# A change to a kernel

A Trainium2 kernel in Tile. Each change is traced through the code before it is run; then its result is given, and at the end why.

## The inputs

From the reference program:

~~~python
D_MODEL = 2048
BATCH = 1
SEQ = 256
DEPTH = 1
BLOCK = 128
N_BRANCH = 4
BRANCH_W = D_MODEL // 4
A_HEADS = 4
A_HD = BRANCH_W // (2 * A_HEADS)
B_WIDTH = BRANCH_W
B_BLOCKS = 8
B_CONV = 4
B_C = 8.0
C_HEADS = 4
C_HD = BRANCH_W // C_HEADS
D_HEADS = 8
D_KV = 2
D_GROUP = D_HEADS // D_KV
D_HD = BRANCH_W // D_HEADS
WINDOW = 128
D_FF = -(-8 * D_MODEL // (3 * 256)) * 256
IN_SIZES = (
    2 * A_HEADS * A_HD, 2 * A_HEADS * A_HD, 2 * A_HEADS * A_HD,
    B_WIDTH, B_WIDTH,
    C_HEADS * C_HD, C_HEADS * C_HD, C_HEADS * C_HD, C_HEADS,
    D_HEADS * D_HD, D_KV * D_HD, D_KV * D_HD,
    N_BRANCH * D_MODEL,
)
IN_COLS = sum(IN_SIZES)
RMS_EPS = 1e-6
NEG_INF = -1e30
kernel_name = 'hybrid_gated_diff_rglru_fox_swa_block'
_drawn_inputs = setup_inputs
def setup_inputs(seed: int = 0) -> dict:
    key = jax.random.key(seed)
    ks = jax.random.split(key, 26)
    f32 = jnp.float32
    def nrm(k, shape, scale):
        return jax.random.normal(k, shape, f32) * scale
    bw = B_WIDTH // B_BLOCKS
    a8 = jax.random.uniform(ks[15], (DEPTH, B_WIDTH), f32, 0.9, 0.999)
    a0 = a8 ** (1.0 / B_C)
    return {
        'x': nrm(ks[0], (BATCH, SEQ, D_MODEL), 1.0),
        'norm_mix': 1.0 + nrm(ks[1], (DEPTH, D_MODEL), 0.02),
        'w_in': nrm(ks[2], (DEPTH, D_MODEL, IN_COLS), D_MODEL ** -0.5),
        'b_gate': nrm(ks[3], (DEPTH, N_BRANCH * D_MODEL), 0.02),
        'diff_lq1': nrm(ks[4], (DEPTH, A_HD), 0.1),
        'diff_lk1': nrm(ks[5], (DEPTH, A_HD), 0.1),
        'diff_lq2': nrm(ks[6], (DEPTH, A_HD), 0.1),
        'diff_lk2': nrm(ks[7], (DEPTH, A_HD), 0.1),
        'diff_subln': 1.0 + nrm(ks[8], (DEPTH, 2 * A_HD), 0.02),
        'lru_conv_w': nrm(ks[9], (DEPTH, B_CONV, B_WIDTH), B_CONV ** -0.5),
        'lru_conv_b': nrm(ks[10], (DEPTH, B_WIDTH), 0.02),
        'lru_wa': nrm(ks[11], (DEPTH, B_BLOCKS, bw, bw), bw ** -0.5),
        'lru_ba': nrm(ks[12], (DEPTH, B_WIDTH), 0.02),
        'lru_wx': nrm(ks[13], (DEPTH, B_BLOCKS, bw, bw), bw ** -0.5),
        'lru_bx': nrm(ks[14], (DEPTH, B_WIDTH), 0.02),
        'lru_lambda': jnp.log(a0) - jnp.log1p(-a0),
        'fox_b_f': 2.0 + nrm(ks[16], (DEPTH, C_HEADS), 0.5),
        'swa_sinks': nrm(ks[17], (DEPTH, D_HEADS), 0.5),
        'w_branch': nrm(ks[18], (DEPTH, N_BRANCH, BRANCH_W, D_MODEL), BRANCH_W ** -0.5),
        'w_out': nrm(ks[19], (DEPTH, D_MODEL, D_MODEL), D_MODEL ** -0.5),
        'norm_ffn': 1.0 + nrm(ks[20], (DEPTH, D_MODEL), 0.02),
        'w_ffn_gate': nrm(ks[21], (DEPTH, D_MODEL, D_FF), D_MODEL ** -0.5),
        'w_ffn_up': nrm(ks[22], (DEPTH, D_MODEL, D_FF), D_MODEL ** -0.5),
        'w_ffn_down': nrm(ks[23], (DEPTH, D_FF, D_MODEL), D_FF ** -0.5),
        'norm_final': 1.0 + nrm(ks[24], (D_MODEL,), 0.02),
    }
def setup_inputs(seed=0):
    import zlib
    import numpy as np
    out = dict(_drawn_inputs(seed))
    spreads = {}
    factors = {'norm_mix': 2.989,
     'b_gate': 8.0,
     'diff_lk1': 4.223,
     'diff_lq2': 4.431,
     'diff_subln': 19.555,
     'lru_ba': 22.145,
     'lru_bx': 46.198,
     'swa_sinks': 44.648,
     'norm_ffn': 4.325,
     'norm_final': 22.847,
     'lru_conv_b': 4.82}
    for name, (base, spread) in spreads.items():
        noise = np.random.default_rng([zlib.crc32(name.encode()), seed]).standard_normal(out[name].shape)
        drawn = base * np.exp(spread * noise) if base else spread * noise
        out[name] = jnp.asarray(drawn.astype(out[name].dtype))
    for name, factor in factors.items():
        out[name] = (out[name] * factor).astype(out[name].dtype)
    return out
~~~

## The kernel

This version passes the check below. Parts that the changes do not touch are left out, as marked.

~~~python
from contextlib import ExitStack
import concourse.bass as bass
import concourse.tile as tile
from concourse import mybir
from concourse.masks import make_identity
from concourse._compat import with_exitstack
F32 = mybir.dt.float32
F32R = mybir.dt.float32r
AF = mybir.ActivationFunctionType
ALU = mybir.AluOpType
AX = mybir.AxisListType
P = 128
S = 256
D = 2048
NKT = D // P
DFF = 5632
NFT = DFF // P
NEG = -1.0e30
EPS = 1.0e-6
LAM_INIT = 0.2
C_AQ, C_AK, C_AV, C_BX, C_BG, C_CQ, C_CK, C_CV, C_CF, C_GZ = (
    0, 512, 1024, 1536, 2048, 2560, 3072, 3584, 4096, 4868)
W_CF = 772
@with_exitstack
def hybrid_block_kernel(
    ctx: ExitStack,
    tc: tile.TileContext,
    x, norm_mix, w_in, b_gate, diff_lq1, diff_lk1, diff_lq2, diff_lk2, diff_subln,
# ... lines 29 to 31 left out
):
# ... lines 33 to 37 left out
    w_out = w_out[0]
    w_fg = w_ffn_gate[0]
    w_fu = w_ffn_up[0]
    w_fd = w_ffn_down[0]
    const = ctx.enter_context(tc.tile_pool(name="const", bufs=1))
    small = ctx.enter_context(tc.tile_pool(name="small", bufs=2))
    wp = ctx.enter_context(tc.tile_pool(name="wp", bufs=4))
    uv = ctx.enter_context(tc.tile_pool(name="uv", bufs=1))
    psa = ctx.enter_context(tc.tile_pool(name="psa", bufs=2, space=bass.MemoryType.PSUM))
    psb = ctx.enter_context(tc.tile_pool(name="psb", bufs=4, space=bass.MemoryType.PSUM))
    def act(o, i, f=AF.Copy, **kw):
        return nc.scalar.activation(o, i, f, **kw)
    def tt(o, a, b, op, eng=None):
        return (eng or nc.vector).tensor_tensor(out=o, in0=a, in1=b, op=op)
    def ts(o, a, s1, s2, op0, op1=None):
        if op1 is None:
            return nc.vector.tensor_scalar(out=o, in0=a, scalar1=s1, scalar2=None, op0=op0)
        return nc.vector.tensor_scalar(out=o, in0=a, scalar1=s1, scalar2=s2, op0=op0, op1=op1)
    def stt(o, a, s, b, op0, op1, **kw):
        return nc.vector.scalar_tensor_tensor(out=o, in0=a, scalar=s, in1=b, op0=op0, op1=op1, **kw)
    def bank():
        return psb.tile([P, 512], F32, tag="ps", name="ps")
    def rd(t):
        return t.bitcast(F32)
    ident = const.tile([P, P], F32, name="ident")
    pg = const.tile([NKT, P], F32, name="pg")
    nc.scalar.dma_start(pg, norm_mix[0].rearrange("(k p) -> k p", p=P))
    make_identity(nc, ident)
    mhalf = const.tile([P, 8], F32, name="mhalf")
    nc.vector.memset(mhalf, -0.5)
    warm = const.tile([P, 8], F32, name="warm")
    act(warm, mhalf, AF.Square)
    def rsqrt(o, ms, n, scale=None):
        t = ms if scale is None else small.tile([P, n], F32, tag=f"rq_t{n}", name="rq_t")
        y = small.tile([P, n], F32, tag=f"rq_y{n}", name="rq_y")
        z = small.tile([P, n], F32, tag=f"rq_z{n}", name="rq_z")
        if scale is not None:
            ts(t, ms, scale, EPS, ALU.mult, ALU.add)
        tt(y, t, mhalf[:, :n], ALU.pow, nc.gpsimd)
        tt(z, y, y, ALU.mult)
        tt(z, z, t, ALU.mult)
        ts(z, z, -0.5, 1.5, ALU.mult, ALU.add)
        tt(o, y, z, ALU.mult)
    def log1p_series(o, e, n):
        t = small.tile([P, n], F32, tag=f"lp_t{n}", name="lp_t")
        z2 = small.tile([P, n], F32, tag=f"lp_z{n}", name="lp_z2")
        acc = small.tile([P, n], F32, tag=f"lp_a{n}", name="lp_a")
        ts(t, e, 2.0, None, ALU.add)
        nc.vector.reciprocal(t, t)
        tt(t, t, e, ALU.mult)
        tt(z2, t, t, ALU.mult)
        ts(acc, z2, 2.0 / 17.0, 2.0 / 15.0, ALU.mult, ALU.add)
        for k in (13, 11, 9, 7, 5, 3, 1):
            tt(acc, acc, z2, ALU.mult)
            ts(acc, acc, 2.0 / k, None, ALU.add)
        tt(o, acc, t, ALU.mult)
    def wpiece(src, nk, n, pin=False):
        raw = wp.tile([P, nk, n], F32, tag="raw", name="raw", bufs=5)
        nc.sync.dma_start(raw, src.rearrange("(k p) n -> p k n", p=P))
        hi = wp.tile([P, nk, n], F32R, tag="whi", name="whi")
        lo = wp.tile([P, nk, n], F32R, tag="wlo", name="wlo")
        ins = (act(hi, raw), tt(lo, raw, rd(hi), ALU.subtract))
        if pin:
            for i in ins:
                tc.keep_in_program_order(i)
        return hi, lo
    def mm3(acc, xh, xl, kt, t, wh, wl, first, last, pin=False):
        a = xh[:, kt, t * P:(t + 1) * P]
        b = xl[:, kt, t * P:(t + 1) * P]
        for x_, w_, st, sp_ in ((a, wh, first, False), (a, wl, False, False), (b, wh, False, last)):
            m = nc.tensor.matmul(acc, x_, w_, start=st, stop=sp_)
            if pin:
                tc.keep_in_program_order(m)
    later = []
    parity = [0]
    def chunk(w, xh, xl, nkt, at=4, tail=0):
        parity[0] ^= 1
        accs = [psa.tile([P, 512], F32, tag=f"acc{parity[0]}", name="acc") for _ in range(2)]
        rest = []
        for k0 in range(0, nkt, 2):
            if k0 == at:
                while later:
                    later.pop(0)()
            hi, lo = wpiece(w[k0 * P:(k0 + 2) * P, :], 2, 512)
            for j in range(2):
                kt = k0 + j
                for t in range(2):
                    if t and kt >= nkt - tail:
                        rest.append((kt, hi[:, j, :], lo[:, j, :]))
                        continue
                    mm3(accs[t], xh, xl, kt, t, hi[:, j, :], lo[:, j, :], kt == 0, kt == nkt - 1,
                        pin=kt >= nkt - tail)
        for kt, h, lo in rest:
            mm3(accs[1], xh, xl, kt, 1, h, lo, kt == 0, kt == nkt - 1, pin=True)
        return accs
    def trans_bank(nat, c0, nblk):
        pt = bank()
        for i in range(nblk):
            for t in range(2):
                nc.tensor.transpose(pt[:, i * S + t * P:i * S + (t + 1) * P],
                                    nat[:, t, (c0 + i) * P:(c0 + i + 1) * P], ident)
        return pt
    def to_T(nat, th, tl, kt0, nblk=4, c0=0, gcol=None, pin=False):
        for i in range(0, nblk, 2):
            pt = trans_bank(nat, c0 + i, 2)
            if gcol is None:
                h = th[:, kt0 + i:kt0 + i + 2, :].rearrange("p a b -> p (a b)")
                lo = tl[:, kt0 + i:kt0 + i + 2, :].rearrange("p a b -> p (a b)")
                act(h, pt)
                tt(lo, pt, rd(h), ALU.subtract)
            else:
                for j in range(2):
                    g = gcol(i + j)
                    ins = (act(th[:, kt0 + i + j, :], pt[:, j * S:(j + 1) * S], scale=g),
                           stt(tl[:, kt0 + i + j, :], pt[:, j * S:(j + 1) * S], g,
                               rd(th[:, kt0 + i + j, :]), ALU.mult, ALU.subtract))
                    if pin:
                        for m in ins:
                            tc.keep_in_program_order(m)
    y12 = ExitStack()
    yp = y12.enter_context(tc.tile_pool(name="yp", bufs=1))
    gx = ExitStack()
    gp = gx.enter_context(tc.tile_pool(name="gp", bufs=2, side="right"))
    att = ExitStack()
    ap_ = att.enter_context(tc.tile_pool(name="attn", bufs=1, side="right"))
    uth = uv.tile([P, NKT, S], F32R, tag="th", name="uth")
    utl = uv.tile([P, NKT, S], F32R, tag="tl", name="utl")
    zb = const.tile([P, 512], mybir.dt.bfloat16, name="zb")
    nc.vector.memset(zb, 0.0)
    warm_ps = bank()
    def pe_warm(n):
        for _ in range(n):
            tc.keep_in_program_order(nc.tensor.matmul(warm_ps, zb[:, :P], zb, start=True, stop=True))
    pe_warm(6)
    ptg = bank()
    nc.tensor.transpose(ptg[:, :NKT], pg, ident[:NKT, :NKT])
    gmix = const.tile([P, NKT], F32, name="gmix")
    nc.vector.tensor_copy(gmix, ptg[:, :NKT])
    ss = small.tile([P, 2, 4], F32, name="ss")
    xq_tiles = []
    accd = [psa.tile([P, 512], F32, tag=f"acc{1 - i // 2}", name="acc") for i in range(4)]
    n1 = W_CF - 512
    def x_load(kt):
        if kt % 4 == 0:
            xq_tiles.append(gp.tile([P, 2, 512], F32, tag="gate" if kt % 8 else "mixed", name="xq"))
        c0 = kt % 4 * P
        nc.sync.dma_start(xq_tiles[-1][:, :, c0:c0 + S],
                          x[:, kt * P:(kt + 2) * P].rearrange("(t p) n -> p t n", p=P))
    def x_trans(kt):
        pt = trans_bank(xq_tiles[kt // 4], kt % 4, 1)[:, :S]
        g = gmix[:, kt:kt + 1]
        tc.keep_in_program_order(act(uth[:, kt, :], pt, scale=g))
        tc.keep_in_program_order(stt(utl[:, kt, :], pt, g, rd(uth[:, kt, :]), ALU.mult, ALU.subtract))
    x_load(0)
    x_trans(0)
    pe_warm(3)
    for kt in range(NKT):
        hi, lo = wpiece(w_in[kt * P:(kt + 1) * P, C_CF:C_CF + W_CF], 1, W_CF, pin=True)
        if kt == 1:
            x_load(2)
        elif kt % 2 == 0 and 2 <= kt < NKT - 2:
            x_load(kt + 2)
        if kt < NKT - 1:
            x_trans(kt + 1)
        for t in range(2):
            mm3(accd[t][:, :n1], uth, utl, kt, t, hi[:, 0, :n1], lo[:, 0, :n1], kt == 0, kt == NKT - 1)
        for t in range(2):
            mm3(accd[2 + t], uth, utl, kt, t, hi[:, 0, n1:], lo[:, 0, n1:], kt == 0, kt == NKT - 1)
        if kt % 4 in (1, 2):
            junk = ap_.tile([P, 512], F32, tag="junk", name="junk")
            q, t = kt // 4, kt % 4 - 1
            tc.keep_in_program_order(act(junk, xq_tiles[q][:, t, :], AF.Square, accum_out=ss[:, t, q:q + 1]))
    pr = ap_.tile([P, P], F32, name="pr")
    nc.gpsimd.memset(pr, 0.0)
# ... lines 212 to 218 left out
    ptp = bank()
    nc.tensor.transpose(ptp[:, :P], pr, ident)
    prm = const.tile([P, 64], F32, name="prm")
    nc.vector.tensor_copy(prm, ptp[:, :64])
    gffn = prm[:, 0:16]
    gsub = small.tile([P, 1], F32, name="gsub", bufs=1)
    ts(gsub, prm[:, 48:49], 1.0 - LAM_INIT, None, ALU.mult)
    wab = ap_.tile([P, 4, P], F32, name="wab")
    wxb = ap_.tile([P, 4, P], F32, name="wxb")
# ... lines 228 to 232 left out
    sinks = ap_.tile([P, 8], F32, name="sinks")
    nc.gpsimd.dma_start(sinks, swa_sinks[0].partition_broadcast(P))
    foxb = ap_.tile([P, 4], F32, name="foxb")
    nc.gpsimd.dma_start(foxb, fox_b_f[0].partition_broadcast(P))
    dl = ap_.tile([P, 4, 64], F32, name="dl")
    for i, v in enumerate((diff_lq1, diff_lq2, diff_lk1, diff_lk2)):
        nc.gpsimd.dma_start(dl[:, i, :], v[0].partition_broadcast(P))
    nba = ap_.tile([P, S], F32, name="nba")
    nc.gpsimd.iota(nba, pattern=[[1, S]], base=-P, channel_multiplier=-1,
                   allow_small_or_imprecise_dtypes=True)
    nc.gpsimd.affine_select(out=nba, in_=nba, pattern=[[-1, S]], compare_op=ALU.is_ge,
                            fill=NEG, base=P, channel_multiplier=1)
    nbd = ap_.tile([P, S], F32, name="nbd")
    nc.gpsimd.affine_select(out=nbd, in_=nba, pattern=[[1, S]], compare_op=ALU.is_ge,
                            fill=NEG, base=-1, channel_multiplier=-1)
    cmask = ap_.tile([P, S], F32, name="cmask")
# ... lines 249 to 251 left out
    tri = ap_.tile([P, S], F32, name="tri")
# ... lines 253 to 255 left out
    hmask = ap_.tile([P, 2], F32, name="hmask")
# ... lines 257 to 261 left out
    ms = small.tile([P, 2], F32, name="ms", bufs=1)
    nc.vector.tensor_reduce(out=ms, in_=ss, axis=AX.X, op=ALU.add)
    rstd = const.tile([P, 2], F32, name="rstd")
    rsqrt(rstd, ms, 2, 1.0 / D)
    rstd8 = const.tile([P, 2], F32, name="rstd8")
    ts(rstd8, rstd, 0.125, None, ALU.mult)
    rstdc = const.tile([P, 2], F32, name="rstdc")
    ts(rstdc, rstd, float(P) ** -0.5, None, ALU.mult)
    def evac_nat(accs, r, tag="nat"):
        t4 = ap_.tile([P, 2, 512], F32, tag=tag, name="nat4", bufs=3 if tag == "nat" else None)
        act(t4[:, 0, :], accs[0], scale=r[:, 0:1])
        ts(t4[:, 1, :], accs[1], r[:, 1:2], None, ALU.mult)
        return t4
    def t4tile(name):
        return ap_.tile([P, 4, S], F32, tag="t4", name=name, bufs=6)
    def qT_of(nat, name):
        qT = t4tile(name)
        for i in (0, 2):
            pt = trans_bank(nat, i, 2)
            act(qT[:, i:i + 2, :].rearrange("p a b -> p (a b)"), pt)
        return qT
    def y_out(yn, n, gcol=None):
        yh = yp.tile([P, 4, S], F32R, tag=f"yh{n}", name="yh")
        yl = yp.tile([P, 4, S], F32R, tag=f"yl{n}", name="yl")
        to_T(yn, yh, yl, 0, gcol=gcol)
        return yh, yl
    def softmax_T(pw, nkt):
        pt = bank()
        for i in range(2):
            for kt in range(nkt):
                nc.tensor.transpose(pt[:, (i * nkt + kt) * P:(i * nkt + kt + 1) * P],
                                    pw[:, i, kt * P:(kt + 1) * P], ident)
        wT = ap_.tile([P, 2, 2 * P], F32, tag="wT", name="wT", bufs=2)
        act(wT[:, :, :nkt * P], pt[:, :2 * nkt * P].rearrange("p (a b) -> p a b", a=2))
        return wT
    cfx = ap_.tile([P, 2, 4], F32, name="cfx")
    dqn = ap_.tile([P, 2, 512], F32, tag="nat", name="dqn", bufs=3)
    dkd = ap_.tile([P, 2, 2, 2, 64], F32, name="dkd")
    dvn = ap_.tile([P, 2, P], F32, name="dvn")
# ... lines 301 to 308 left out
    def branch_D():
        qT = qT_of(dqn, "dqT")
        kp = t4tile("dkp").rearrange("p (g h) s -> p g h s", g=2)
# ... lines 312 to 318 left out
        nsink = ap_.tile([P, 8], F32, name="nsink")
        tc.keep_in_program_order(ts(nsink, sinks, -1.0, None, ALU.mult))
        yn = ap_.tile([P, 2, 512], F32, tag="nat", name="ynD", bufs=3)
        for qb in range(2):
# ... lines 323 to 326 left out
            den = small.tile([P, 8], F32, tag="den", name="den")
            for j in range(4):
# ... lines 329 to 332 left out
                L = ap_.tile([P, 2, S], F32, tag="L", name="L", bufs=4)[:, :, :nk]
# ... lines 334 to 336 left out
                nm = small.tile([P, 2], F32, tag="nm", name="nm")
                nc.vector.tensor_reduce(out=nm, in_=L, axis=AX.X, op=ALU.max, negate=True)
                tt(nm, nm, nsink[:, 2 * j:2 * j + 2], ALU.min)
                sd = small.tile([P, 2], F32, tag="sd", name="sd")
                tt(sd, sinks[:, 2 * j:2 * j + 2], nm, ALU.add)
                act(sd, sd, AF.Exp)
                sm = small.tile([P, 2], F32, tag="sm", name="sm")
# ... lines 344 to 358 left out
    bxn = evac_nat(acc_bx, rstd)
    def to_ch(nat, dst):
        for i in (0, 2):
            pt = trans_bank(nat, i, 2)
            act(dst[:, i:i + 2], pt.rearrange("p (a b) -> p a b", a=2))
    xbp = ap_.tile([P, 4, S + 3], F32, name="xbp")
# ... lines 365 to 372 left out
    sp = small.tile([P, 4], F32, name="sp", bufs=1)
    nl = small.tile([P, 4], F32, name="nl", bufs=1)
# ... lines 375 to 380 left out
    nsp8 = small.tile([P, 4], F32, name="nsp8", bufs=1)
# ... lines 382 to 414 left out
    yBh = yp.tile([P, 4, S], F32R, tag="yh1", name="yh")
    yBl = yp.tile([P, 4, S], F32R, tag="yl1", name="yl")
    act(f4(yBh), f4(gb))
    tt(f4(yBl), f4(gb), rd(f4(yBh)), ALU.subtract)
    nlf = small.tile([P, 8], F32, name="nlf", bufs=1)
    cx = cfx.rearrange("p a b -> p (a b)")
    cneg = small.tile([P, 8], F32, name="cneg", bufs=1)
# ... lines 422 to 432 left out
    ncq = small.tile([P, 8], F32, name="ncq", bufs=1)
    nc.vector.tensor_copy(ncq, pcq[:, 0:8])
    acc = chunk(w_in[:, C_CQ:C_CQ + 512], uth, utl, NKT)
    cqT = qT_of(evac_nat(acc, rstdc), "cqT")
    acc = chunk(w_in[:, C_CK:C_CK + 512], uth, utl, NKT)
    ckT = qT_of(evac_nat(acc, rstd), "ckT")
    acc = chunk(w_in[:, C_CV:C_CV + 512], uth, utl, NKT)
    cvn = evac_nat(acc, rstd)
    def branch_C():
        yn = ap_.tile([P, 2, 512], F32, tag="nat", name="ynC", bufs=3)
        for qb in range(2):
# ... lines 444 to 447 left out
            sm = small.tile([P, 4], F32, tag="smc", name="smc")
            for j in range(2):
                L = ap_.tile([P, 2, S], F32, tag="L", name="L", bufs=4)[:, :, :nk]
                pl = bank()
                for hf in range(2):
                    h = 2 * j + hf
                    o = pl[:, hf * S:hf * S + nk]
                    nc.tensor.matmul(o, cqT[:, h, qb * P:(qb + 1) * P], ckT[:, h, 0:nk],
                                     start=True, stop=False)
                    nc.tensor.matmul(o, nlb[:, h, :], tri[:, 0:nk], start=False, stop=(qb == 0))
                    if qb:
                        nc.tensor.matmul(pl[:, hf * S + P:(hf + 1) * S], nlb[:, 4 + h, :], tri[:, 0:P],
                                         start=False, stop=True)
                    stt(L[:, hf, :], o, ncq[:, 4 * qb + h:4 * qb + h + 1], bias, ALU.subtract, ALU.add)
                nm = small.tile([P, 2], F32, tag="nm", name="nm")
                nc.vector.tensor_reduce(out=nm, in_=L, axis=AX.X, op=ALU.max, negate=True)
                for hf in range(2):
                    act(L[:, hf, :], L[:, hf, :], AF.Exp, bias=nm[:, hf:hf + 1],
                        accum_out=sm[:, 2 * j + hf:2 * j + hf + 1])
                wT = softmax_T(L, nkt)
                for hf in range(2):
                    h = 2 * j + hf
                    for kt in range(nkt):
                        nc.tensor.matmul(py[:, h * P:(h + 1) * P], wT[:, hf, kt * P:(kt + 1) * P],
                                         cvn[:, kt, h * P:(h + 1) * P], start=(kt == 0), stop=(kt == nkt - 1))
            nc.vector.reciprocal(sm, sm)
            tt(yn[:, qb, :].rearrange("p (h d) -> p h d", h=4), py.rearrange("p (h d) -> p h d", h=4),
               sm.unsqueeze(2).to_broadcast([P, 4, P]), ALU.mult)
        return y_out(yn, 2)
    yC = branch_C()
    lamt = small.tile([P, 4], F32, name="lamt", bufs=1)
    tt(dl[:, 0:2, :], dl[:, 0:2, :], dl[:, 2:4, :], ALU.mult)
    nc.vector.tensor_reduce(out=lamt[:, 0:2], in_=dl[:, 0:2, :], axis=AX.X, op=ALU.add)
    act(lamt[:, 0:2], lamt[:, 0:2], AF.Exp)
    tt(lamt[:, 2:3], lamt[:, 1:2], lamt[:, 0:1], ALU.subtract)
    ts(lamt[:, 2:3], lamt[:, 2:3], LAM_INIT, None, ALU.subtract)
    acc = chunk(w_in[:, C_AQ:C_AQ + 512], uth, utl, NKT)
    aqT = qT_of(evac_nat(acc, rstd8), "aqT")
    acc = chunk(w_in[:, C_AK:C_AK + 512], uth, utl, NKT)
    akn = evac_nat(acc, rstd)
    akp = [t4tile("akp").rearrange("p (a b) c -> p a b c", a=2) for _ in range(2)]
    for i in (0, 2):
        pt = trans_bank(akn, i, 2)
        pv = pt.rearrange("p (a b) -> p a b", a=2)
        act(akp[i // 2][:, :, 0, :], pv, scale=hmask[:, 0:1])
        ts(akp[i // 2][:, :, 1, :], pv, hmask[:, 1:2], None, ALU.mult)
    acc = chunk(w_in[:, C_AV:C_AV + 512], uth, utl, NKT)
    avn = evac_nat(acc, rstd)
    def branch_A():
        yn = ap_.tile([P, 2, 512], F32, tag="nat", name="ynA", bufs=3)
        for qb in range(2):
            nk = (qb + 1) * P
            nkt = qb + 1
            bias = nba if qb else nba[:, P:S]
            py = bank()
            sm = small.tile([P, 4, 2], F32, tag="sma", name="sma")
            rc = small.tile([P, 4], F32, tag="rca", name="rca")
            for j in range(2):
                W = ap_.tile([P, 2, S], F32, tag="L", name="W", bufs=4)[:, :, :nk]
                for hf in range(2):
                    h = 2 * j + hf
                    pl = bank()
                    nc.tensor.matmul(pl[:, :2 * nk], aqT[:, h, qb * P:(qb + 1) * P], akp[j][:, hf, :, 0:nk],
                                     start=True, stop=True)
                    L = ap_.tile([P, 2, S], F32, tag="L", name="L", bufs=4)[:, :, :nk]
                    stt(L, bias.unsqueeze(1).to_broadcast([P, 2, nk]), 2.0 ** -(2 * (h + 1)),
                        pl[:, :2 * nk].rearrange("p (a b) -> p a b", a=2), ALU.mult, ALU.add)
                    nm = small.tile([P, 2], F32, tag="nm", name="nm")
                    nc.vector.tensor_reduce(out=nm, in_=L, axis=AX.X, op=ALU.max, negate=True)
                    for m in range(2):
                        act(L[:, m, :], L[:, m, :], AF.Exp, bias=nm[:, m:m + 1], accum_out=sm[:, h, m:m + 1])
                    nc.vector.reciprocal(rc[:, h:h + 1], sm[:, h, 1:2])
                    stt(rc[:, h:h + 1], sm[:, h, 0:1], lamt[:, 2:3], rc[:, h:h + 1], ALU.mult, ALU.mult)
                    stt(W[:, hf, :], L[:, 1, :], rc[:, h:h + 1], L[:, 0, :], ALU.mult, ALU.add)
                wT = softmax_T(W, nkt)
                for hf in range(2):
                    h = 2 * j + hf
                    for kt in range(nkt):
                        nc.tensor.matmul(py[:, h * P:(h + 1) * P], wT[:, hf, kt * P:(kt + 1) * P],
                                         avn[:, kt, h * P:(h + 1) * P], start=(kt == 0), stop=(kt == nkt - 1))
            r0 = small.tile([P, 4], F32, tag="r0a", name="r0a")
            nc.vector.reciprocal(r0, sm[:, :, 0])
            y4 = yn[:, qb, :].rearrange("p (h d) -> p h d", h=4)
            tt(y4, py.rearrange("p (h d) -> p h d", h=4), r0.unsqueeze(2).to_broadcast([P, 4, P]), ALU.mult)
            sq = ap_.tile([P, 512], F32, tag="junk", name="sqa")
            tt(sq, yn[:, qb, :], yn[:, qb, :], ALU.mult, nc.gpsimd)
            m4 = small.tile([P, 4], F32, tag="m4", name="m4")
            nc.vector.tensor_reduce(out=m4, in_=sq.rearrange("p (h d) -> p h d", h=4), axis=AX.X, op=ALU.add)
            rsqrt(r0, m4, 4, 1.0 / P)
            tt(y4, y4, r0.unsqueeze(2).to_broadcast([P, 4, P]), ALU.mult)
        return y_out(yn, 0, gcol=lambda i: gsub)
    yA = branch_A()
    att.close()
    mx = ExitStack()
    mxp = mx.enter_context(tc.tile_pool(name="mxp", bufs=1, side="right"))
    mth = mxp.tile([P, NKT, S], F32R, name="mth")
    mtl = mxp.tile([P, NKT, S], F32R, name="mtl")
# ... lines 545 to 548 left out
    for c, n in units:
        if n == 1:
            mixed_of[c] = gp.tile([P, 2, 512], F32, tag="mixed", name="mixed")
        mixed = mixed_of[c]
        col = n * D + c * 512
        bb = gp.tile([P, 512], F32, tag="bb", name="bb")
        nc.gpsimd.dma_start(bb, b_gate[0, col:col + 512].partition_broadcast(P))
        ag = chunk(w_in[:, C_GZ + col:C_GZ + col + 512], uth, utl, NKT)
        gate = gp.tile([P, 2, 512], F32, tag="gate", name="gate")
        for t in range(2):
            stt(gate[:, t, :], ag[t], rstd[:, t:t + 1], bb, ALU.mult, ALU.add)
        act(gate, gate, AF.Sigmoid)
        pp = chunk(w_branch[n, :, c * 512:(c + 1) * 512], ys[n][0], ys[n][1], 4)
        for t in range(2):
            if n == 1:
                tt(mixed[:, t, :], gate[:, t, :], pp[t], ALU.mult)
            else:
                tt(gate[:, t, :], gate[:, t, :], pp[t], ALU.mult)
                tt(mixed[:, t, :], mixed[:, t, :], gate[:, t, :], ALU.add, nc.gpsimd)
        if n == 0:
            later.append(lambda m=mixed, c=c: to_T(m, mth, mtl, 4 * c))
    y12.close()
    hp = ctx.enter_context(tc.tile_pool(name="hp", bufs=1))
    hn = hp.tile([P, 2, D], F32, name="hn")
    fp = ctx.enter_context(tc.tile_pool(name="fp", bufs=2))
    vth = uv.tile([P, NKT, S], F32R, tag="th", name="vth")
    vtl = uv.tile([P, NKT, S], F32R, tag="tl", name="vtl")
    ss2 = small.tile([P, 2, 4], F32, name="ss2", bufs=1)
    def sumsq(dst, src):
        junk = fp.tile([P, 512], F32, tag="junk", name="junk2", bufs=1)
        act(junk, src, AF.Square, accum_out=dst)
    for c in range(4):
        cs = slice(c * 512, (c + 1) * 512)
        nc.sync.dma_start(hn[:, :, cs], x[:, cs].rearrange("(t p) n -> p t n", p=P))
        acc = chunk(w_out[:, cs], mth, mtl, NKT)
        for t in range(2):
            tt(hn[:, t, cs], hn[:, t, cs], acc[t], ALU.add)
        later.append(lambda c=c, cs=cs: to_T(hn[:, :, cs], vth, vtl, 4 * c,
                                             gcol=lambda i: gffn[:, 4 * c + i:4 * c + i + 1]))
        for t in range(2):
            sumsq(ss2[:, t, c:c + 1], hn[:, t, cs])
    mx.close()
    gx.close()
    rstd2 = const.tile([P, 2], F32, name="rstd2")
    ms2 = small.tile([P, 2], F32, name="ms2", bufs=1)
    nc.vector.tensor_reduce(out=ms2, in_=ss2, axis=AX.X, op=ALU.add)
    rsqrt(rstd2, ms2, 2, 1.0 / D)
    hid = ctx.enter_context(tc.tile_pool(name="hid", bufs=1))
    hth = hid.tile([P, NFT, S], F32R, name="hth")
    htl = hid.tile([P, NFT, S], F32R, name="htl")
    for f in range(DFF // 512):
        fs = slice(f * 512, (f + 1) * 512)
        ag = chunk(w_fg[:, fs], vth, vtl, NKT)
        hd = fp.tile([P, 2, 512], F32, tag="hd", name="hd")
        for t in range(2):
            act(hd[:, t, :], ag[t], AF.Silu, scale=rstd2[:, t:t + 1])
        au = chunk(w_fu[:, fs], vth, vtl, NKT)
        for t in range(2):
            stt(hd[:, t, :], au[t], rstd2[:, t:t + 1], hd[:, t, :], ALU.mult, ALU.mult)
        later.append(lambda hd=hd, f=f: to_T(hd, hth, htl, 4 * f))
    gfin = uv.tile([P, D], F32, tag="th", name="gfin")
    nc.gpsimd.dma_start(gfin, norm_final.partition_broadcast(P))
    ss3 = small.tile([P, 2, 4], F32, name="ss3", bufs=1)
    pre3 = small.tile([P, 2], F32, name="pre3", bufs=1)
    for c in range(4):
        cs = slice(c * 512, (c + 1) * 512)
        acc = chunk(w_fd[:, cs], hth, htl, NFT, tail=8 if c == 3 else 0)
        for t in range(2):
            tt(hn[:, t, cs], hn[:, t, cs], acc[t], ALU.add)
            sumsq(ss3[:, t, c:c + 1], hn[:, t, cs])
            if c < 3:
                tt(hn[:, t, cs], hn[:, t, cs], gfin[:, cs], ALU.mult, nc.gpsimd)
                continue
            ms3, r, z, r3 = (small.tile([P, 1], F32, tag=f"r3{i}", name="r3") for i in range(4))
            stt(ms3, ss3[:, t, 3:4], 1.0 / D, pre3[:, t:t + 1], ALU.mult, ALU.add)
            tt(r, ms3, mhalf[:, 0:1], ALU.pow, nc.gpsimd)
            tc.keep_in_program_order(tt(hn[:, t, cs], hn[:, t, cs], gfin[:, cs], ALU.mult))
            stt(z, ms3, r, r, ALU.mult, ALU.mult)
            ts(z, z, -0.5, 1.5, ALU.mult, ALU.add)
            tt(r3, r, z, ALU.mult)
            for i in range(4):
                o = hn[:, t, i * 512:(i + 1) * 512]
                if i % 2:
                    act(o, o, scale=r3)
                else:
                    ts(o, o, r, z, ALU.mult, ALU.mult)
                nc.sync.dma_start(out[t * P:(t + 1) * P, i * 512:(i + 1) * 512], o)
        if c == 2:
            nc.vector.tensor_reduce(out=pre3, in_=ss3[:, :, 0:3], axis=AX.X, op=ALU.add)
            ts(pre3, pre3, 1.0 / D, EPS, ALU.mult, ALU.add)
_INS = ['x', 'norm_mix', 'w_in', 'b_gate', 'diff_lq1', 'diff_lk1', 'diff_lq2', 'diff_lk2', 'diff_subln',
        'lru_conv_w', 'lru_conv_b', 'lru_wa', 'lru_ba', 'lru_wx', 'lru_bx', 'lru_lambda',
        'fox_b_f', 'swa_sinks', 'w_branch', 'w_out', 'norm_ffn', 'w_ffn_gate', 'w_ffn_up', 'w_ffn_down',
        'norm_final']
_OUTS = [((1, 256, 2048), 'float32')]
def kernel(**inputs):
# ... lines 645 to 648 left out
    from concourse.bass_utils import run_bass_kernel_spmd as _run
    nc = _bacc.Bacc("TRN2", target_bir_lowering=False, num_devices=1)
    arrays, args = {}, []
    for name in _INS:
        a = _np.ascontiguousarray(inputs[name])
        arrays[f"in_{name}_dram"] = a
        args.append(nc.dram_tensor(f"in_{name}_dram", a.shape, _mybir.dt.from_np(a.dtype), kind="ExternalInput").ap())
    for i, (shape, dtype) in enumerate(_OUTS):
        dt = _mybir.dt.from_np(_np.dtype(dtype))
        args.append(nc.dram_tensor(f"out_{i}_dram", shape, dt, kind="ExternalOutput").ap())
    with _tile.TileContext(nc, schedule_with_timeline_sim=True) as tc:
        hybrid_block_kernel(tc, *args)
    r = _run(nc, [arrays], core_ids=[0])
    got = tuple(r.results[0][f"out_{i}_dram"] for i in range(len(_OUTS)))
    return got[0]
~~~

## The check

Each version is built for the chip and then run in the instruction-level simulator with its race detector on. The run must end, and the outputs must be finite and agree with the reference within bounds. A version can fail by a data race, a semaphore race, a deadlock, NaN or inf, wrong values, a read of memory that it has not written, or a refusal by the build. The simulator fills memory that was never written with NaN and refuses most reads of bytes that still belong to an earlier tile. Tile gives a tile its slot at its first write; tiles of one tag take their slots in the order in which the code first writes them, while other ready work may be reordered; a deadlock over slots is found when the kernel is built. The race detector takes semaphore waits and drains, with what follows from them, as order. Queue order serves between TensorE's matmuls and transposes, except in the row-tile case below; on another engine it does not order a compute instruction's write after an earlier compute instruction's read, whatever the distance. It also counts as data races, when nothing orders them, two engines on one PSUM bank and 32-partition quadrant, reads included; two matmuls from different row tiles of one tiling mode into one bank and quadrant; and two Pool instructions in which different Q7 cores both read or both write the same 16 partitions, the cores being counted from each operand's start partition. A wait on an engine's compute instruction covers its earlier compute instructions. Most reads of SBUF or PSUM bytes last written under another tensor's name are refused, padding included.

## Change 1, to the kernel above

~~~diff
--- before.py
+++ after.py
@@ -43,8 +43,9 @@
     small = ctx.enter_context(tc.tile_pool(name="small", bufs=2))
     wp = ctx.enter_context(tc.tile_pool(name="wp", bufs=4))
     uv = ctx.enter_context(tc.tile_pool(name="uv", bufs=1))
-    psa = ctx.enter_context(tc.tile_pool(name="psa", bufs=2, space=bass.MemoryType.PSUM))
-    psb = ctx.enter_context(tc.tile_pool(name="psb", bufs=4, space=bass.MemoryType.PSUM))
+    ps_early = ExitStack()
+    psa = ps_early.enter_context(tc.tile_pool(name="psa", bufs=2, space=bass.MemoryType.PSUM))
+    psb = ps_early.enter_context(tc.tile_pool(name="psb", bufs=4, space=bass.MemoryType.PSUM))
     def act(o, i, f=AF.Copy, **kw):
         return nc.scalar.activation(o, i, f, **kw)
     def tt(o, a, b, op, eng=None):
@@ -55,8 +56,12 @@
         return nc.vector.tensor_scalar(out=o, in0=a, scalar1=s1, scalar2=s2, op0=op0, op1=op1)
     def stt(o, a, s, b, op0, op1, **kw):
         return nc.vector.scalar_tensor_tensor(out=o, in0=a, scalar=s, in1=b, op0=op0, op1=op1, **kw)
+    late = {"psum": None, "turn": 0}
     def bank():
-        return psb.tile([P, 512], F32, tag="ps", name="ps")
+        if late["psum"] is None:
+            return psb.tile([P, 512], F32, tag="ps", name="ps")
+        late["turn"] = (late["turn"] + 1) % 4
+        return late["psum"].tile([P, 512], F32, tag=f"p{(1, 5, 7, 6)[late['turn']]}", name="ps")
     def rd(t):
         return t.bitcast(F32)
     ident = const.tile([P, P], F32, name="ident")
@@ -92,7 +97,7 @@
             ts(acc, acc, 2.0 / k, None, ALU.add)
         tt(o, acc, t, ALU.mult)
     def wpiece(src, nk, n, pin=False):
-        raw = wp.tile([P, nk, n], F32, tag="raw", name="raw", bufs=5)
+        raw = wp.tile([P, nk, n], F32, tag="raw", name="raw", bufs=4)
         nc.sync.dma_start(raw, src.rearrange("(k p) n -> p k n", p=P))
         hi = wp.tile([P, nk, n], F32R, tag="whi", name="whi")
         lo = wp.tile([P, nk, n], F32R, tag="wlo", name="wlo")
@@ -137,7 +142,7 @@
                 nc.tensor.transpose(pt[:, i * S + t * P:i * S + (t + 1) * P],
                                     nat[:, t, (c0 + i) * P:(c0 + i + 1) * P], ident)
         return pt
-    def to_T(nat, th, tl, kt0, nblk=4, c0=0, gcol=None, pin=False):
+    def to_T(nat, th, tl, kt0, nblk=4, c0=0, gcol=None, pin=False, also=None):
         for i in range(0, nblk, 2):
             pt = trans_bank(nat, c0 + i, 2)
             if gcol is None:
@@ -146,6 +151,12 @@
                 act(h, pt)
                 tt(lo, pt, rd(h), ALU.subtract)
             else:
+                if also is not None and (kt0 + i) // 2 in also[0]:
+                    s_i = also[0].index((kt0 + i) // 2)
+                    v = late["tmp"].tile([P, 512], F32, tag="u1", name="sv").rearrange("p (a b) -> p a b", a=2)
+                    for j in range(2):
+                        act(v[:, j, :], pt[:, j * S:(j + 1) * S], scale=gcol(i + j))
+                    s_sums(v, also[1][:, s_i], also[2][:, s_i])
                 for j in range(2):
                     g = gcol(i + j)
                     ins = (act(th[:, kt0 + i + j, :], pt[:, j * S:(j + 1) * S], scale=g),
@@ -154,6 +165,85 @@
                     if pin:
                         for m in ins:
                             tc.keep_in_program_order(m)
+    def s_sums(v, sh, sl):
+        w = late["tmp"].tile([P, 512], F32, tag="u0", name="ssum").rearrange("p (a b) -> p a b", a=4)
+        a11, a21, a12, a22 = v[:, 0, 0:P], v[:, 0, P:S], v[:, 1, 0:P], v[:, 1, P:S]
+        tt(w[:, 0, :], a21, a22, ALU.subtract)
+        tt(w[:, 1, :], w[:, 0, :], a11, ALU.subtract)
+        tt(w[:, 2, :], a11, a21, ALU.subtract)
+        tt(w[:, 3, :], a12, w[:, 1, :], ALU.add)
+        act(sh, w)
+        tt(sl, w, rd(sh), ALU.subtract)
+    def mm3s(acc, a, w, first, last, pin=False):
+        for x_, w_, st, sp_ in ((a[0], w[0], first, False), (a[0], w[1], False, False), (a[1], w[0], False, last)):
+            m = nc.tensor.matmul(acc, x_, w_, start=st, stop=sp_)
+            if pin:
+                tc.keep_in_program_order(m)
+    def s_weights(wl, wr, kp, sx):
+        rows = slice(kp * 2 * P, (kp + 1) * 2 * P)
+        x_ = sx.tile([P, 4, 512], F32, tag="sx", name="sx", bufs=2)
+        nc.sync.dma_start(x_[:, 0:2, :], wr[rows, :].rearrange("(k p) n -> p k n", p=P))
+        nc.sync.dma_start(x_[:, 2:4, :], wl[rows, :].rearrange("(k p) n -> p k n", p=P))
+        e = sx.tile([P, 3, 512], F32, tag="se", name="se", bufs=1)
+        h, lo = (sx.tile([P, 4, 512], F32R, tag=t, name=t, bufs=2) for t in ("sh", "sl"))
+        eh, el = (sx.tile([P, 3, 512], F32R, tag=t, name=t, bufs=2) for t in ("seh", "sel"))
+        tt(e[:, 0, :], x_[:, 0, :], x_[:, 1, :], ALU.add)
+        tt(x_[:, 0, :], x_[:, 0, :], x_[:, 2, :], ALU.add)
+        tt(e[:, 1, :], x_[:, 0, :], x_[:, 1, :], ALU.add)
+        tt(e[:, 2, :], e[:, 1, :], x_[:, 3, :], ALU.add)
+        act(h, x_)
+        tt(lo, x_, rd(h), ALU.subtract)
+        act(eh, e)
+        tt(el, e, rd(eh), ALU.subtract)
+        t1, r2, l1, l2 = ((h[:, i, :], lo[:, i, :]) for i in range(4))
+        t3, t2, t4 = ((eh[:, i, :], el[:, i, :]) for i in range(3))
+        return l1, l2, r2, t1, t2, t3, t4
+    def pair(wl, wr, nkp, skps, a_of, sx, mid, split=0):
+        pq = late["psum"]
+        names = (1, 5, 7, 6, 2, 3, 4, 8) if skps else (2, 3, 4, 8)
+        b = {i: pq.tile([P, 512], F32, tag=f"p{i}", name=f"p{i}") for i in names}
+        left = {2: nkp * 2 - len(skps), 3: nkp * 2 - len(skps), 4: nkp * 2 - len(skps), 8: 2 * (nkp - len(skps))}
+        for i in (1, 5, 6, 7):
+            left[i] = len(skps)
+        begun = set()
+        def go(i, a, w, pin=False):
+            left[i] -= 1
+            mm3s(b[i], a, w, i not in begun, left[i] == 0, pin)
+            begun.add(i)
+        held = []
+        for kp in range(nkp):
+            blk, sums = a_of(kp, kp in skps)
+            if kp in skps:
+                l1, l2, r2, t1, t2, t3, t4 = s_weights(wl, wr, kp, sx)
+                go(1, blk(0, 0), l1)
+                go(5, sums(0), t1)
+                go(7, sums(2), t3)
+                go(6, sums(1), t2)
+                go(2, blk(1, 0), l2)
+                go(3, sums(3), r2)
+                go(4, blk(1, 1), t4)
+                if kp == skps[-1]:
+                    mid(b)
+                continue
+            if not skps and kp == 2:
+                mid(b)
+            rows = slice(kp * 2 * P, (kp + 1) * 2 * P)
+            lh, ll = wpiece(wl[rows, :], 2, 512)
+            rh, rl = wpiece(wr[rows, :], 2, 512)
+            todo = [(i, [(blk(j, t), (wh[:, j, :], wl_[:, j, :])) for j in range(2)])
+                    for i, t, wh, wl_ in ((2, 0, lh, ll), (3, 0, rh, rl), (4, 1, lh, ll), (8, 1, rh, rl))]
+            if kp >= nkp - split:
+                held.append(todo)
+                continue
+            for i, prods in todo:
+                for a, w in prods:
+                    go(i, a, w)
+        for q in range(4):
+            for todo in held:
+                i, prods = todo[q]
+                for a, w in prods:
+                    go(i, a, w, pin=True)
+        return b
     y12 = ExitStack()
     yp = y12.enter_context(tc.tile_pool(name="yp", bufs=1))
     gx = ExitStack()
@@ -570,12 +660,16 @@
     y12.close()
     hp = ctx.enter_context(tc.tile_pool(name="hp", bufs=1))
     hn = hp.tile([P, 2, D], F32, name="hn")
-    fp = ctx.enter_context(tc.tile_pool(name="fp", bufs=2))
+    fp = ctx.enter_context(tc.tile_pool(name="fp", bufs=1))
+    FS = (0, 3, 5)
+    late["tmp"] = fp
+    vsh = fp.tile([P, len(FS), 4, P], F32R, name="vsh")
+    vsl = fp.tile([P, len(FS), 4, P], F32R, name="vsl")
     vth = uv.tile([P, NKT, S], F32R, tag="th", name="vth")
     vtl = uv.tile([P, NKT, S], F32R, tag="tl", name="vtl")
     ss2 = small.tile([P, 2, 4], F32, name="ss2", bufs=1)
     def sumsq(dst, src):
-        junk = fp.tile([P, 512], F32, tag="junk", name="junk2", bufs=1)
+        junk = fp.tile([P, 512], F32, tag="u2", name="junk2", bufs=1)
         act(junk, src, AF.Square, accum_out=dst)
     for c in range(4):
         cs = slice(c * 512, (c + 1) * 512)
@@ -583,7 +677,7 @@
         acc = chunk(w_out[:, cs], mth, mtl, NKT)
         for t in range(2):
             tt(hn[:, t, cs], hn[:, t, cs], acc[t], ALU.add)
-        later.append(lambda c=c, cs=cs: to_T(hn[:, :, cs], vth, vtl, 4 * c,
+        later.append(lambda c=c, cs=cs: to_T(hn[:, :, cs], vth, vtl, 4 * c, also=(FS, vsh, vsl),
                                              gcol=lambda i: gffn[:, 4 * c + i:4 * c + i + 1]))
         for t in range(2):
             sumsq(ss2[:, t, c:c + 1], hn[:, t, cs])
@@ -593,36 +687,97 @@
     ms2 = small.tile([P, 2], F32, name="ms2", bufs=1)
     nc.vector.tensor_reduce(out=ms2, in_=ss2, axis=AX.X, op=ALU.add)
     rsqrt(rstd2, ms2, 2, 1.0 / D)
-    hid = ctx.enter_context(tc.tile_pool(name="hid", bufs=1))
-    hth = hid.tile([P, NFT, S], F32R, name="hth")
-    htl = hid.tile([P, NFT, S], F32R, name="htl")
+    ps_early.close()
+    late["psum"] = ctx.enter_context(tc.tile_pool(name="pq", bufs=1, space=bass.MemoryType.PSUM))
+    sx = ctx.enter_context(tc.tile_pool(name="sxp", bufs=1))
+    dr = ctx.enter_context(tc.tile_pool(name="dr", bufs=1, space=bass.MemoryType.DRAM))
+    hid = []
+    def hid_out(hd, f):
+        hs = fp.tile([P, 4, S], F32, tag="hs", name="hs")
+        for i in (0, 2):
+            pt = trans_bank(hd, i, 2)
+            act(hs[:, i:i + 2, :].rearrange("p a b -> p (a b)"), pt)
+        d = dr.tile([P, 4, S], F32, name=f"hid{f}")
+        nc.gpsimd.dma_start(d, hs)
+        hid.append(d)
+    def v_of(kp, with_sums):
+        def blk(j, t):
+            o = slice(t * P, (t + 1) * P)
+            return vth[:, 2 * kp + j, o], vtl[:, 2 * kp + j, o]
+        def sums(i):
+            q = FS.index(kp)
+            return vsh[:, q, i, :], vsl[:, q, i, :]
+        return blk, sums
+    def mid_sums(b):
+        u = [fp.tile([P, 512], F32, tag=f"u{i}", name="u") for i in range(4)]
+        act(u[0], b[1])
+        tt(u[2], u[0], b[6], ALU.add)
+        tt(u[1], u[2], b[7], ALU.add)
+        tt(u[2], b[5], u[2], ALU.subtract)
+        tt(u[3], b[5], u[1], ALU.subtract)
+        return u
+    def run_later():
+        while later:
+            later.pop(0)()
     for f in range(DFF // 512):
         fs = slice(f * 512, (f + 1) * 512)
-        ag = chunk(w_fg[:, fs], vth, vtl, NKT)
+        kept = []
+        def mid(b):
+            kept.extend(mid_sums(b))
+            run_later()
+        b = pair(w_fg[:, fs], w_fu[:, fs], NKT // 2, FS[:2] if f == 0 else FS, v_of, sx, mid, split=1)
         hd = fp.tile([P, 2, 512], F32, tag="hd", name="hd")
         for t in range(2):
-            act(hd[:, t, :], ag[t], AF.Silu, scale=rstd2[:, t:t + 1])
-        au = chunk(w_fu[:, fs], vth, vtl, NKT)
-        for t in range(2):
-            stt(hd[:, t, :], au[t], rstd2[:, t:t + 1], hd[:, t, :], ALU.mult, ALU.mult)
-        later.append(lambda hd=hd, f=f: to_T(hd, hth, htl, 4 * f))
+            tt(hd[:, t, :], kept[t], b[(2, 4)[t]], ALU.add)
+            act(hd[:, t, :], hd[:, t, :], AF.Silu, scale=rstd2[:, t:t + 1])
+            tt(kept[2 + t], kept[2 + t], b[(3, 8)[t]], ALU.add)
+            stt(hd[:, t, :], kept[2 + t], rstd2[:, t:t + 1], hd[:, t, :], ALU.mult, ALU.mult)
+        later.append(lambda hd=hd, f=f: hid_out(hd, f))
     gfin = uv.tile([P, D], F32, tag="th", name="gfin")
     nc.gpsimd.dma_start(gfin, norm_final.partition_broadcast(P))
     ss3 = small.tile([P, 2, 4], F32, name="ss3", bufs=1)
     pre3 = small.tile([P, 2], F32, name="pre3", bufs=1)
-    for c in range(4):
-        cs = slice(c * 512, (c + 1) * 512)
-        acc = chunk(w_fd[:, cs], hth, htl, NFT, tail=8 if c == 3 else 0)
+    ah = uv.tile([P, 4, 2, 2 * S], F32R, tag="tl", name="ah")
+    DS = (0, 3, 6, 9, 12)
+    def h_of(kp, with_sums):
+        v = fp.tile([P, 512], F32, tag=("u1", "u3")[kp % 2], name="hv").rearrange("p (a b) -> p a b", a=2)
+        nc.sync.dma_start(v, hid[kp // 2][:, kp % 2 * 2:kp % 2 * 2 + 2, :])
+        q = kp % 4
+        act(ah[:, q, 0, :], v.rearrange("p a b -> p (a b)"))
+        tt(ah[:, q, 1, :], v.rearrange("p a b -> p (a b)"), rd(ah[:, q, 0, :]), ALU.subtract)
+        if with_sums:
+            i = DS.index(kp) % len(FS)
+            s_sums(v, hsh[:, i], hsl[:, i])
+        def blk(j, t):
+            o = slice(j * S + t * P, j * S + (t + 1) * P)
+            return ah[:, q, 0, o], ah[:, q, 1, o]
+        return blk, lambda n: (hsh[:, i, n, :], hsl[:, i, n, :])
+    hsh, hsl = vsh, vsl
+    for cc in range(2):
+        cols = [slice((2 * cc + i) * 512, (2 * cc + i + 1) * 512) for i in range(2)]
+        def mid(b):
+            u = mid_sums(b)
+            for t in range(2):
+                for i in range(2):
+                    o = hn[:, t, cols[i]]
+                    tt(o, o, u[2 * i + t], ALU.add)
+            run_later()
+        b = pair(w_fd[:, cols[0]], w_fd[:, cols[1]], NFT // 2, DS, h_of, sx, mid, split=2 if cc else 1)
         for t in range(2):
-            tt(hn[:, t, cs], hn[:, t, cs], acc[t], ALU.add)
-            sumsq(ss3[:, t, c:c + 1], hn[:, t, cs])
-            if c < 3:
-                tt(hn[:, t, cs], hn[:, t, cs], gfin[:, cs], ALU.mult, nc.gpsimd)
+            for i in range(2):
+                o = hn[:, t, cols[i]]
+                tt(o, o, b[((2, 3), (4, 8))[t][i]], ALU.add)
+                sumsq(ss3[:, t, 2 * cc + i:2 * cc + i + 1], o)
+                if cc == 0 or i == 0:
+                    tt(o, o, gfin[:, cols[i]], ALU.mult, nc.gpsimd)
+            if cc == 0:
                 continue
-            ms3, r, z, r3 = (small.tile([P, 1], F32, tag=f"r3{i}", name="r3") for i in range(4))
-            stt(ms3, ss3[:, t, 3:4], 1.0 / D, pre3[:, t:t + 1], ALU.mult, ALU.add)
+            ms3, r, z, r3, p3 = (small.tile([P, 1], F32, tag=f"r3{i}", name="r3") for i in range(5))
+            nc.vector.tensor_reduce(out=p3, in_=ss3[:, t, 0:3], axis=AX.X, op=ALU.add)
+            ts(p3, p3, 1.0 / D, EPS, ALU.mult, ALU.add)
+            stt(ms3, ss3[:, t, 3:4], 1.0 / D, p3, ALU.mult, ALU.add)
             tt(r, ms3, mhalf[:, 0:1], ALU.pow, nc.gpsimd)
-            tc.keep_in_program_order(tt(hn[:, t, cs], hn[:, t, cs], gfin[:, cs], ALU.mult))
+            tc.keep_in_program_order(tt(o, o, gfin[:, cols[1]], ALU.mult))
             stt(z, ms3, r, r, ALU.mult, ALU.mult)
             ts(z, z, -0.5, 1.5, ALU.mult, ALU.add)
             tt(r3, r, z, ALU.mult)
@@ -633,9 +788,6 @@
                 else:
                     ts(o, o, r, z, ALU.mult, ALU.mult)
                 nc.sync.dma_start(out[t * P:(t + 1) * P, i * 512:(i + 1) * 512], o)
-        if c == 2:
-            nc.vector.tensor_reduce(out=pre3, in_=ss3[:, :, 0:3], axis=AX.X, op=ALU.add)
-            ts(pre3, pre3, 1.0 / D, EPS, ALU.mult, ALU.add)
 _INS = ['x', 'norm_mix', 'w_in', 'b_gate', 'diff_lq1', 'diff_lk1', 'diff_lq2', 'diff_lk2', 'diff_subln',
         'lru_conv_w', 'lru_conv_b', 'lru_wa', 'lru_ba', 'lru_wx', 'lru_bx', 'lru_lambda',
         'fox_b_f', 'swa_sinks', 'w_branch', 'w_out', 'norm_ffn', 'w_ffn_gate', 'w_ffn_up', 'w_ffn_down',
~~~

### Trace

1. The hunks in order.
 - PSUM pools `psa` and `psb` move into `ps_early`. `bank()` gains a late mode over tags p1, p5, p7, p6.
 - `raw` goes from 5 to 4 slots.
 - `to_T` gains `also`, which writes block sums into `vsh`/`vsl` through tags u1 and u0.
 - New helpers are `s_sums`, `mm3s`, `s_weights` and `pair`, a seven-product block multiply over banks p1..p8.
 - `fp` drops to bufs=1, with tags u0..u3, hd, hs, vsh and vsl.
 - The hidden activations move from SBUF (`hth`, `htl`) to DRAM tiles `hid{f}`.
 - The down projection runs two column pairs through ring `ah` (tag tl). The final statistics use `p3` instead of `pre3`.

2. Is the algebra right? With `x_` = (b12, b22, b11, b21), `e[0]` = b12+b22 is formed before `x_[:, 0]` becomes b11+b12. Then `e[1]` = b11+b12+b22 and `e[2]` adds b21. The returned order gives t3=e0, t2=e1, t4=e2. The activation sums are w0=a21-a22, w1=w0-a11, w2=a11-a21, w3=a12+w1.
 - Left, t=0: p1+p2 = a11b11 + a12b21. Right.
 - Left, t=1: p1+p6+p7+p4. The a11 terms are b11-(b11+b12+b22)+(b12+b22)=0, a21 leaves b11, a22 leaves b21. Right.
 - Right, t=0: p5-p1-p6+p3. a11 gives -b11+b11+b12+b22-b22 = b12, a12 gives b22, a21 and a22 cancel. Right.
 - Right, t=1: p5-p1-p6-p7. a11 cancels, a21 leaves b12, a22 leaves b22. Right.

 `mid_sums` forms exactly these: u0=p1, u1=p1+p6+p7, u2=p5-(p1+p6), u3=p5-u1, and reads the old u2 before overwriting it.

3. Start and stop flags. FFN with FS: nkp=8, so `left[2]` = 16-3 = 13, met by 3 sum products and 5·2 plain ones. `left[8]` = 10, met by 5·2. At f=0 with (0, 3): 14 = 2+12. Down: 44-5 = 39 = 5+17·2, and bank 8 has 34. Every product decrements once, the held ones included, so `first` occurs once per bank and `last` on the final matmul. Each accumulator is a whole 2 KiB bank, so no `first_mm` clears another group's bits, which the Trainium skill's PSUM page warns of.

4. PSUM slots. `ps_early.close()` frees 2·2+4 = 8 banks; `pq` has 8 tags of one bank. Does anything still use the old pools? `chunk` is not called after that line, and the pending `to_T` for c=3 calls `bank()` at run time, when `late["psum"]` is set. At f=0 it takes p5 then p7, after `mid_sums` has read b5 and b7; their slots can be released. `hid_out(0)` at f=1 then takes p6, p1. The next pair's b1, b5, b6, b7 follow in code order, and the transposes' readers are `act` calls with no need of the later banks. No cycle arises.

5. Are the sums and `vth` written before use? The w_out chunks run c=0, 1, 2's closures inside chunks 1, 2, 3, covering kp 0..5, and so FS entries 0, 3 and 5. c=3 covers kp 6 and 7; it runs in f=0's `mid` at kp==3, before kp 6 is traced. In that closure no kp lies in FS, so u1 and u0 are not requested while `kept` holds them.

6. Could the u tags deadlock? FFN: `kept` holds u0..u3 until the `hd` lines; between, only `hid_out` (tag hs) runs. `hd` has one slot: f-1's tile is last read in f's `mid`, before f writes its own. Down: hv alternates u1 (even kp) and u3 (odd). At kp 12, hv uses u1 and is consumed by `act`, `tt` and `s_sums`; then `mid` takes u0..u3 and adds them into `hn` at once. kp 13 takes u3 afterwards. `sumsq` takes u2 after that. First writes follow code order and releases never wait on a later tile.

7. DRAM tiles. `hid_out` for f runs in f+1's mid; f=10 runs in the first down `mid` at kp 12. `hid[10]` is first read at kp 20. Layout: `hs` is [block, 256 rows], the read slice takes blocks `kp % 2 * 2` and the next of `hid[kp // 2]`, matching rows kp·256. Each of the eleven has its own `name=f"hid{f}"`; the default tag is described as the variable name (`d`), which leaves a doubt: does an explicit name serve? Other untagged tiles all have distinct variables or names, so the printed lines do not settle it; the per-f name suggests the separate-tag reading.

8. Rings by hand. `ah` is 4·2·512·4 = 16384 bytes, the size of the tl slot. For cc=1, split=2 holds kp 20 and 21 in quarters 0 and 1; nothing overwrites them afterwards. Four held weight pieces fill the four whi/wlo slots and no fifth is asked for first. `hsh` index for DS is 0, 1, 2, 0, 1; the overwrite at kp 9 follows kp 0's reads, and Tile tracks that write after read. `i` in `h_of`'s lambda is set whenever sums are used.

9. Space at the end, per partition:
 - sxp: 16384 + 6144 + 32768 + 24576 = 79872.
 - fp: hd 4096, hs 4096, u 8192, vsh/vsl 12288, total 28672.
 - hp 16384, uv 32768, wp 3·4·4096 = 49152.
 - Sum 206848.

 Printed const tiles: ident 512, pg 512, zb 1024, prm 256, and the rest about 256, near 2560. small, padded to 32 bytes a slot, comes to roughly 2.1 KB, with the five r3 tags at 320. Total near 211.5 KB decimal against about 208 KiB (about 212,800 bytes). About 1.3 KB is left; left-out lines may add a few small tiles, so this is tight but within the limit on the printed lines.

10. Operands. Every DVE two-input op has at most one PSUM input: `tt(u[2], u[0], b[6], …)`, `tt(hd…, kept[t], b[…], …)`. Pool `tt` with gfin is SBUF only. F32R tiles are written as F32R by `act`, `tt` and `stt`. The DMAs avoid PSUM.

11. Tail. `o` after the inner loop is i=1, so the pinned gfin multiply hits columns of cc=1, i=1, which the Pool line skips. `ss3` columns 0..2 are written before `p3` reduces them; EPS is added once in `p3`. `pre3` is left without a writer or reader, so no unwritten read arises.

12. Weighing. Algebra, counts, bank reuse and write-before-read all close. The riskiest new access is the read of `hid[10]` at kp 20, closed by `run_later()` in the kp 12 `mid`. Left open are the narrow SBUF margin, which would show at the build, and the default tag of the DRAM tiles. The forecast is a pass.

Verdict before the run: it passes the check (chance of passing: 77 in 100).

### Result

The version passed the check. It also gave the right result on a Trainium2 chip.

## Why change 1 passed

A near version deadlocked:

~~~text
DeadlockException: Deadlock detected!
Tile hv_10204 (needed by I-10205, InstDMACopy from kernel.py::746) is waiting for a slot of tag 'hd' of pool 'fp' (bufs=1); all of that tag's slots are held by hd_10096.
Tile sx_11079 (needed by I-11080, InstDMACopy from kernel.py::185) is waiting for a slot of tag 'sx' (without tag= or offset=, a tile's tag is its name) of pool 'sxp' (bufs=2); all of that tag's slots are held by sx_10503, sx_10629.
Tile ps_10680 (needed by I-10681, InstMatmult from kernel.py::142) is waiting for a slot of tag 'p6' of pool 'pq' (bufs=1); all of that tag's slots are held by p6_10113.
[cut]
~~~

From that version to this one:

~~~diff
--- before.py
+++ after.py
@@ -740,10 +740,7 @@
     ah = uv.tile([P, 4, 2, 2 * S], F32R, tag="tl", name="ah")
     DS = (0, 3, 6, 9, 12)
-    hv = {}
     def h_of(kp, with_sums):
-        if kp % 2 == 0:
-            hv[0] = fp.tile([P, 4, S], F32, tag=("hs", "hd")[kp // 2 % 2], name="hv")
-            nc.sync.dma_start(hv[0], hid[kp // 2])
-        v = hv[0][:, kp % 2 * 2:kp % 2 * 2 + 2, :]
+        v = fp.tile([P, 512], F32, tag=("u1", "u3")[kp % 2], name="hv").rearrange("p (a b) -> p a b", a=2)
+        nc.sync.dma_start(v, hid[kp // 2][:, kp % 2 * 2:kp % 2 * 2 + 2, :])
         q = kp % 4
         act(ah[:, q, 0, :], v.rearrange("p a b -> p (a b)"))
~~~

The easiest place to break is the slot `h_of` takes while the last `hd` tile (f=10) still waits in `later`. That tile's readers, the transposes of `hid_out`, come only at `run_later()` in the down `mid`, at kp 12, the last entry of `DS`.

The near version put `hv` in `("hs", "hd")[kp // 2 % 2]`, so kp 2 asked for `hd` (bufs=1). Its message names this: `hv_10204` waits for `hd_10096`. Releasing that needs the transposes into `ps_10680`, which waits for `p6_10113`, likely the down pair's b[6]: the bank sequence (p5, p7, then p6, p1) gives the twelfth `later` run p6 first. b[6] is read only in `mid`, after the kp 3 to 12 products, which need `hv_10204` and the `hv` tiles after it. The cycle closes. The waiting `sx_11079` is likely downstream.

The deciding rule comes from the message and code: a one-slot tag cannot be requested again while it is held by a tile whose last reader is traced later and depends on the request. This version uses `tag=("u1", "u3")[kp % 2]`. The f=10 `kept` tiles in those slots are read in the `tt` and `stt` lines before `pair` starts, and each `hv` is consumed in its own `h_of`, so no request up to kp 12 waits on `mid`; the `u` tiles that `mid` takes are read there, before kp 13 asks for `u3`.

The trace in hindsight. Step 6 decided it, with step 7 placing f=10's `hid_out` at kp 12. Step 6 stops short of saying that the f=10 `hd` tile stays held through kp 0 to 12, which is what the near version hit. Its "releases never wait on a later tile" is false as worded: the release of that `hd` tile waits on the down pair's banks and `hv` tiles, which is harmless here because none of them asks for `hd`. Its "only `hid_out` (tag hs) runs" is also false at f=0, where the closure is `to_T`; step 5 shows that it asks for no `u` slot.

Step 4 is false in one detail: "the transposes' readers are `act` calls". At f=0 the closure is `to_T` with `gcol`, whose readers are `act` and `stt`; the conclusion stands. The recounted figures agree: 13, 10, 39 and 34 products in a bank, each of three matmuls, 79872, 28672 and 206848 bytes.

Step 9's margin rested on left-out lines, and the build settles it. Step 7's doubt is settled by the message: "without tag= or offset=, a tile's tag is its name", so each `hid{f}` has its own tag.

To carry over. When a change reuses a one-slot tag while work is deferred through a list such as `later`, find where the slot's present holder is last read, and check that this reader, with the banks it needs, does not depend on the new tile.
